# Start-up phase rework: input-tile order, pipeline step order, first z-weight loading and splitting, and a PE warm-up burst

A Trainium2 kernel in Tile, reviewed for correctness before it was run.

## The reference

~~~python
import jax, jax.numpy as jnp
from jax import lax
import numpy as np
D_MODEL = 1024
BATCH = 1
SEQ = 1024
DEPTH = 1
DEC_BATCH = 1
DEC_SEQ = 32
PAST_LEN = 512
CHUNK = 64
BAND_CHUNKS = 8
ATTN_PAST = BAND_CHUNKS * CHUNK
D_MIX = D_MODEL
SSD_WIDTH = D_MIX // 2
SSD_HEAD_DIM = 64
N_SSD_HEADS = SSD_WIDTH // SSD_HEAD_DIM
N_SSD_GROUPS = 2
HEADS_PER_GROUP = N_SSD_HEADS // N_SSD_GROUPS
D_STATE = 128
D_CONV = 4
CONV_DIM = SSD_WIDTH + 2 * N_SSD_GROUPS * D_STATE
ATTN_WIDTH = D_MIX - SSD_WIDTH
ATTN_HEAD_DIM = 64
N_ATTN_HEADS = ATTN_WIDTH // ATTN_HEAD_DIM
MAX_REL = 128
D_FF = -(-8 * D_MODEL // (3 * 256)) * 256
IN_SIZES = [SSD_WIDTH, CONV_DIM, N_SSD_HEADS, ATTN_WIDTH, ATTN_WIDTH, ATTN_WIDTH]
IN_PROJ = sum(IN_SIZES)
IN_SPLITS = [int(s) for s in np.cumsum(IN_SIZES)[:-1]]
EPS = 1e-6
NEG = -1e30
kernel_name = "hymba_ssd_chunkband_stream_step"
def rmsnorm(x, g):
    xf = x.astype(jnp.float32)
    y = xf * lax.rsqrt(jnp.mean(xf * xf, axis=-1, keepdims=True) + EPS)
    return (y * g.astype(jnp.float32)).astype(x.dtype)
def causal_conv(xbc, conv_state, w, b):
    l = xbc.shape[1]
    xpad = jnp.concatenate([conv_state.astype(xbc.dtype), xbc], axis=1)
    out = b
    for tap in range(D_CONV):
        out = out + xpad[:, tap:tap + l] * w[tap]
    return out, xpad[:, -(D_CONV - 1):]
def ssd_scan(x, dt, a, bm, cm, h0, chunk_len):
    bsz, l, nh, p = x.shape
    nc = l // chunk_len
    r = lambda t: t.reshape((bsz, nc, chunk_len) + t.shape[2:])
    x, dt, bm, cm = r(x), r(dt), r(bm), r(cm)
    da_cum = jnp.cumsum(dt * a, axis=2)
    seg = da_cum[:, :, :, None, :] - da_cum[:, :, None, :, :]
    causal = jnp.tril(jnp.ones((chunk_len, chunk_len), bool))[None, None, :, :, None]
    decay = jnp.where(causal, jnp.exp(jnp.where(causal, seg, 0.0)), 0.0)
    xdt = x * dt[..., None]
    scores = jnp.einsum('bcqhn,bcshn->bcqsh', cm, bm) * decay
    y_diag = jnp.einsum('bcqsh,bcshp->bcqhp', scores, xdt)
    decay_to_end = jnp.exp(da_cum[:, :, -1:, :] - da_cum)
    chunk_states = jnp.einsum('bcqhn,bcqh,bcqhp->bchpn', bm, decay_to_end, xdt)
    chunk_decay = jnp.exp(da_cum[:, :, -1, :])
    def step(h, inp):
        s, d = inp
        return d[:, :, None, None] * h + s, h
    h_final, h_prev = lax.scan(step, h0.astype(x.dtype),
                               (jnp.moveaxis(chunk_states, 1, 0), jnp.moveaxis(chunk_decay, 1, 0)))
    h_prev = jnp.moveaxis(h_prev, 0, 1)
    y_off = jnp.einsum('bcqhn,bchpn,bcqh->bcqhp', cm, h_prev, jnp.exp(da_cum))
    return (y_diag + y_off).reshape(bsz, l, nh, p), h_final
def ssd_group(z, xbc, dt_raw, conv_state, h0, chunk_len, conv_w, conv_b, dt_bias, a_log, d_skip, ssd_norm_g):
    xbc, new_conv = causal_conv(xbc, conv_state, conv_w, conv_b)
    xbc = jax.nn.silu(xbc)
    xs, bm, cm = jnp.split(xbc, [SSD_WIDTH, SSD_WIDTH + N_SSD_GROUPS * D_STATE], axis=-1)
    bsz, l, _ = xs.shape
    xs = xs.reshape(bsz, l, N_SSD_HEADS, SSD_HEAD_DIM)
    bm = jnp.repeat(bm.reshape(bsz, l, N_SSD_GROUPS, D_STATE), HEADS_PER_GROUP, axis=2)
    cm = jnp.repeat(cm.reshape(bsz, l, N_SSD_GROUPS, D_STATE), HEADS_PER_GROUP, axis=2)
    dt = jax.nn.softplus(dt_raw + dt_bias)
    a = -jnp.exp(a_log)
    y, h_final = ssd_scan(xs, dt, a, bm, cm, h0, chunk_len)
    y = (y + d_skip[:, None] * xs).reshape(bsz, l, SSD_WIDTH)
    y = rmsnorm(y * jax.nn.silu(z), ssd_norm_g)
    return y, new_conv, h_final
def rel_bias_lookup(rel_table, rel):
    return rel_table[:, jnp.clip(rel, -MAX_REL, MAX_REL) + MAX_REL].astype(jnp.float32)
def band_attention_prompt(q, k, v, rel_table):
    bsz, l, nh, hd = q.shape
    nc = l // CHUNK
    band = ATTN_PAST + CHUNK
    pad = ((0, 0), (ATTN_PAST, 0), (0, 0), (0, 0))
    kp, vp = jnp.pad(k, pad), jnp.pad(v, pad)
    idx = jnp.arange(nc)[:, None] * CHUNK + jnp.arange(band)[None, :]
    kb, vb = kp[:, idx], vp[:, idx]
    qc = q.reshape(bsz, nc, CHUNK, nh, hd)
    rel = jnp.arange(CHUNK)[:, None] + ATTN_PAST - jnp.arange(band)[None, :]
    bias = rel_bias_lookup(rel_table, rel)
    valid = idx >= ATTN_PAST
    s = jnp.einsum('bcqhd,bckhd->bchqk', qc, kb).astype(jnp.float32) * (ATTN_HEAD_DIM ** -0.5) + bias[None, None]
    s = jnp.where(valid[None, :, None, None, :], s, NEG)
    pr = jax.nn.softmax(s, axis=-1).astype(v.dtype)
    o = jnp.einsum('bchqk,bckhd->bcqhd', pr, vb)
    return o.reshape(bsz, l, nh * hd)
def attention_sample(q, k, v, cache_k, cache_v, rel_table):
    bsz, l, nh, hd = q.shape
    cr = cache_k.shape[1]
    kk = jnp.concatenate([cache_k.astype(k.dtype), k], axis=1)
    vv = jnp.concatenate([cache_v.astype(v.dtype), v], axis=1)
    kpos = jnp.concatenate([jnp.arange(cr) - cr, jnp.arange(l)])
    rel = jnp.arange(l)[:, None] - kpos[None, :]
    bias = rel_bias_lookup(rel_table, rel)
    s = jnp.einsum('bqhd,bkhd->bhqk', q, kk).astype(jnp.float32) * (ATTN_HEAD_DIM ** -0.5) + bias[None]
    pr = jax.nn.softmax(s, axis=-1).astype(v.dtype)
    o = jnp.einsum('bhqk,bkhd->bqhd', pr, vv)
    return o.reshape(bsz, l, nh * hd)
def layer(x, conv_state, ssm_state, cache_k, cache_v, chunk_len,
          norm_mix_g, w_in, conv_w, conv_b, dt_bias, a_log, d_skip, ssd_norm_g,
          q_norm_g, k_norm_g, rel_bias, w_out, norm_ffn_g, w_gate, w_up, w_down):
    bsz, l, _ = x.shape
    h = rmsnorm(x, norm_mix_g)
    u = h @ w_in
    z, xbc, dt_raw, q, k, v = jnp.split(u, IN_SPLITS, axis=-1)
    y_ssd, new_conv, new_ssm = ssd_group(z, xbc, dt_raw, conv_state, ssm_state, chunk_len,
                                         conv_w, conv_b, dt_bias, a_log, d_skip, ssd_norm_g)
    q = rmsnorm(q.reshape(bsz, l, N_ATTN_HEADS, ATTN_HEAD_DIM), q_norm_g)
    k = rmsnorm(k.reshape(bsz, l, N_ATTN_HEADS, ATTN_HEAD_DIM), k_norm_g)
    v = v.reshape(bsz, l, N_ATTN_HEADS, ATTN_HEAD_DIM)
    if cache_k is None:
        o = band_attention_prompt(q, k, v, rel_bias)
        keep = min(ATTN_PAST, l)
        new_k, new_v = k[:, l - keep:], v[:, l - keep:]
    else:
        o = attention_sample(q, k, v, cache_k, cache_v, rel_bias)
        new_k, new_v = k, v
    x = x + jnp.concatenate([y_ssd, o], axis=-1) @ w_out
    f = rmsnorm(x, norm_ffn_g)
    x = x + (jax.nn.silu(f @ w_gate) * (f @ w_up)) @ w_down
    return x, new_k, new_v, new_ssm, new_conv
def setup_inputs(seed: int = 0) -> dict:
    key = jax.random.key(seed)
    ks = jax.random.split(key, 24)
    f32 = jnp.float32
    cache_rows = min(ATTN_PAST, PAST_LEN)
    nrm = lambda k, shape, scale: jax.random.normal(k, shape, f32) * scale
    dt0 = jnp.exp(jax.random.uniform(ks[10], (DEPTH, N_SSD_HEADS), f32, np.log(1e-3), np.log(1e-1)))
    return {
        "x_prompt": nrm(ks[0], (BATCH, SEQ, D_MODEL), 1.0),
        "x_sample": nrm(ks[1], (DEC_BATCH, DEC_SEQ, D_MODEL), 1.0),
        "cache_attn_k": nrm(ks[2], (DEPTH, DEC_BATCH, cache_rows, N_ATTN_HEADS, ATTN_HEAD_DIM), 1.0),
        "cache_attn_v": nrm(ks[3], (DEPTH, DEC_BATCH, cache_rows, N_ATTN_HEADS, ATTN_HEAD_DIM), 1.0),
        "state_ssm": nrm(ks[4], (DEPTH, DEC_BATCH, N_SSD_HEADS, SSD_HEAD_DIM, D_STATE), 0.1),
        "state_conv": nrm(ks[5], (DEPTH, DEC_BATCH, D_CONV - 1, CONV_DIM), 1.0),
        "norm_mix_g": 1.0 + nrm(ks[6], (DEPTH, D_MODEL), 0.02),
        "w_in": nrm(ks[7], (DEPTH, D_MODEL, IN_PROJ), D_MODEL ** -0.5),
        "conv_w": nrm(ks[8], (DEPTH, D_CONV, CONV_DIM), D_CONV ** -0.5),
        "conv_b": nrm(ks[9], (DEPTH, CONV_DIM), 0.02),
        "dt_bias": dt0 + jnp.log(-jnp.expm1(-dt0)),
        "a_log": jnp.log(jax.random.uniform(ks[11], (DEPTH, N_SSD_HEADS), f32, 1.0, 16.0)),
        "d_skip": 1.0 + nrm(ks[12], (DEPTH, N_SSD_HEADS), 0.1),
        "ssd_norm_g": 1.0 + nrm(ks[13], (DEPTH, SSD_WIDTH), 0.02),
        "q_norm_g": 1.0 + nrm(ks[14], (DEPTH, ATTN_HEAD_DIM), 0.02),
        "k_norm_g": 1.0 + nrm(ks[15], (DEPTH, ATTN_HEAD_DIM), 0.02),
        "rel_bias": nrm(ks[16], (DEPTH, N_ATTN_HEADS, 2 * MAX_REL + 1), 0.1),
        "w_out": nrm(ks[17], (DEPTH, D_MIX, D_MODEL), D_MIX ** -0.5),
        "norm_ffn_g": 1.0 + nrm(ks[18], (DEPTH, D_MODEL), 0.02),
        "w_gate": nrm(ks[19], (DEPTH, D_MODEL, D_FF), D_MODEL ** -0.5),
        "w_up": nrm(ks[20], (DEPTH, D_MODEL, D_FF), D_MODEL ** -0.5),
        "w_down": nrm(ks[21], (DEPTH, D_FF, D_MODEL), D_FF ** -0.5),
    }
def reference(x_prompt, x_sample, cache_attn_k, cache_attn_v, state_ssm, state_conv,
              norm_mix_g, w_in, conv_w, conv_b, dt_bias, a_log, d_skip, ssd_norm_g,
              q_norm_g, k_norm_g, rel_bias, w_out, norm_ffn_g, w_gate, w_up, w_down):
    weights = [norm_mix_g, w_in, conv_w, conv_b, dt_bias, a_log, d_skip, ssd_norm_g,
               q_norm_g, k_norm_g, rel_bias, w_out, norm_ffn_g, w_gate, w_up, w_down]
    yp, ys = x_prompt, x_sample
    kp_l, vp_l, sp_l, cp_l, ks_l, vs_l, ss_l, cs_l = [], [], [], [], [], [], [], []
    for i in range(DEPTH):
        wl = [w[i] for w in weights]
        bp = yp.shape[0]
        zero_conv = jnp.zeros((bp, D_CONV - 1, CONV_DIM), yp.dtype)
        zero_ssm = jnp.zeros((bp, N_SSD_HEADS, SSD_HEAD_DIM, D_STATE), yp.dtype)
        yp, kp, vp, sp, cp = layer(yp, zero_conv, zero_ssm, None, None, CHUNK, *wl)
        ys, kn, vn, sn, cn = layer(ys, state_conv[i], state_ssm[i], cache_attn_k[i], cache_attn_v[i],
                                   ys.shape[1], *wl)
        kp_l.append(kp); vp_l.append(vp); sp_l.append(sp); cp_l.append(cp)
        ks_l.append(kn); vs_l.append(vn); ss_l.append(sn); cs_l.append(cn)
    k_prompt, v_prompt = jnp.stack(kp_l), jnp.stack(vp_l)
    ssm_prompt, conv_prompt = jnp.stack(sp_l), jnp.stack(cp_l)
    k_sample, v_sample = jnp.stack(ks_l), jnp.stack(vs_l)
    ssm_sample, conv_sample = jnp.stack(ss_l), jnp.stack(cs_l)
    return (yp, ys, k_prompt, v_prompt, ssm_prompt, conv_prompt, k_sample, v_sample, ssm_sample, conv_sample)
_drawn_inputs = setup_inputs
def setup_inputs(seed=0):
    import zlib
    import numpy as np
    out = dict(_drawn_inputs(seed))
    spreads = {}
    factors = {'ssd_norm_g': 4.497,
     'q_norm_g': 8.0,
     'k_norm_g': 2.987,
     'rel_bias': 8.0,
     'norm_ffn_g': 4.536}
    for name, (base, spread) in spreads.items():
        noise = np.random.default_rng([zlib.crc32(name.encode()), seed]).standard_normal(out[name].shape)
        drawn = base * np.exp(spread * noise) if base else spread * noise
        out[name] = __import__('jax').numpy.asarray(drawn.astype(out[name].dtype))
    for name, factor in factors.items():
        out[name] = (out[name] * factor).astype(out[name].dtype)
    return out
~~~

## The kernel before

This version passed the check below.

Parts that the change does not touch are left out, as marked.

~~~python
from contextlib import ExitStack
import concourse.bass as bass
import concourse.tile as tile
from concourse import mybir
from concourse.masks import make_identity
F32 = mybir.dt.float32
F32R = mybir.dt.float32r
I32 = mybir.dt.int32
BF16 = mybir.dt.bfloat16
AF = mybir.ActivationFunctionType
ALU = mybir.AluOpType
AX = mybir.AxisListType
P = 128
NT = 1056
NK = NT + 512
NTILE = 8
SB = 1024
NS = 32
G3 = 352
H = NT // 2
Q = H // 2
BIG = 1e30
EPS = 1e-6
KB = 8
NF = 22
NP = NF // 2
FC = 2
ZW = 264
X_BUFS = 6
TILES = (0, 8, 1, 2, 3, 4, 5, 6, 7)
START = "n1 n2 n3 s0 z00 n4 z01 L n5 z02 s1 z10 z11 n6 z03 z12 n7 z04 z13 n8 z05 z14 e z06 z15 z07"
SSD_PIECES = 20
QKV_UNITS = 11
WOUT_UNITS = 27
LAG = 2
OB_UNITS = range(9, 36)
def build(tc, a):
    nc = tc.nc
    PSUM = bass.MemoryType.PSUM
    DRAM = bass.MemoryType.DRAM
    top = ExitStack()
    def pool(name, bufs=1, space=None, stack=top, side=None):
        kw = dict(name=name, bufs=bufs)
        if space is not DRAM:
            kw["reuse_waits"] = "tile"
        if space is not None:
            kw["space"] = space
        if side is not None:
            kw["side"] = side
        return stack.enter_context(tc.tile_pool(**kw))
    cp = pool("cp")
    stR = ExitStack()
    cr = pool("cr", stack=stR, side="right")
    stH = ExitStack()
    hp = pool("hp", stack=stH)
    wp = pool("wp", stack=stH)
    dr = pool("dr", space=DRAM)
    stB = ExitStack()
    ps = pool("ps", space=PSUM, stack=stB)
    cnt = [0]
    def nm(s):
        cnt[0] += 1
        return f"{s}_{cnt[0]}"
    BUFS = {"mm": 2, "s": 2, "t": 2}
    def bank(tag, dt=F32):
        return ps.tile([P, 1024 if tag == "s" else 512], dt, tag=tag, bufs=BUFS[tag], name=nm("ps_" + tag))
    def pipelined(gens):
        gens = list(gens)
        live = []
        steps = []
        def step(g):
            if g is not None:
                live.insert(0, g)
            for x in list(live):
                try:
                    next(x)
                except StopIteration:
                    live.remove(x)
        for g in gens:
            steps.append(lambda g=g: step(g))
        return steps, lambda: [step(None) for _ in range(8) if live]
    def merge(*tracks):
        order = sorted(((k + 0.5) / len(tr), n, k) for n, tr in enumerate(tracks) for k in range(len(tr)))
        for _, n, k in order:
            tracks[n][k]()
    kst_d = dr.tile([8, P, NK], F32, name="kst_d")
    qst_d = dr.tile([P, 8, 2, NT], F32, name="qst_d")
    v_d = dr.tile([NT, 512], F32, name="v_d")
    bx_d = dr.tile([8, P, 384], F32, name="bx_d")
    tok_d = dr.tile([NT, 768], F32, name="tok_d")
    bc_d = dr.tile([P, 4, NT], F32, name="bc_d")
    z_d = dr.tile([NT, 512], F32, name="z_d")
    mix_d = dr.tile([2, 8, P, 4, 2, P], F32, name="mix_d")
    xa_d = dr.tile([SB, 1024], F32, name="xa_d")
    xb_d = dr.tile([SB, 1024], F32, name="xb_d")
    act_d = dr.tile([NP, P, 4, 7, 2, P], F32, name="act_d")
    asm_d = dr.tile([P, NF, NS], F32, name="asm_d")
    ident = cp.tile([P, P], F32, name="ident")
    make_identity(nc, ident)
    mhalf = cp.tile([P, 8], F32, name="mhalf")
    nc.gpsimd.memset(mhalf, -0.5)
    idr = cr.tile([P, P], F32R, name="idr")
    nc.vector.tensor_copy(idr, ident)
    xsT = cr.tile([P, KB, NS], F32, name="xsT")
    mixS = cp.tile([P, KB, NS], F32, name="mixS")
    x2s = cp.tile([P, 256], F32, name="x2s")
    def split_unit(src, eng=None, pl=wp, bufs=(3, 5, 5)):
        raw, hi, lo = (pl.tile([P, src.shape[-1]], dt, tag=tag, bufs=b, name=nm(tag))
                       for tag, dt, b in zip(("raw", "whi", "wlo"), (F32, F32R, F32R), bufs))
        nc.sync.dma_start(raw, src)
        nc.scalar.copy(out=hi, in_=raw)
        (eng or nc.gpsimd).tensor_tensor(lo, raw, hi, op=ALU.subtract)
        return raw, hi, lo
    def rsqrt(pl, ss, n, rows, cols):
        m = pl.tile([P, cols], F32, tag=f"rs_m{cols}", bufs=2, name=nm("rs_m"))[:rows]
        r = pl.tile([P, cols], F32, tag=f"rs_r{cols}", bufs=2, name=nm("rs_r"))[:rows]
        nc.gpsimd.tensor_scalar(m, ss, 1.0 / n, EPS, op0=ALU.mult, op1=ALU.add)
        nc.gpsimd.tensor_tensor(r, m, mhalf[:rows, 0:cols], op=ALU.pow)
        return r
    def bc3(v, n):
        return v.unsqueeze(2).broadcast_to([v.shape[0], v.shape[1], n])
    def mm3(ps_, lh, ll, rh, rl, start, stop):
        nc.tensor.matmul(ps_, lhsT=lh, rhs=rh, start=start, stop=False)
        nc.tensor.matmul(ps_, lhsT=lh, rhs=rl, start=False, stop=False)
        nc.tensor.matmul(ps_, lhsT=ll, rhs=rh, start=False, stop=stop)
    def feat_gemm(pb, wh, wl, rh, rl, j):
        c = slice(j * G3, (j + 1) * G3)
        for kb in range(KB):
            nc.tensor.matmul(pb[:, 0:G3], lhsT=wh[:, kb, :], rhs=rh[:, kb, c], start=(kb == 0), stop=False)
            nc.tensor.matmul(pb[:, 0:G3], lhsT=wh[:, kb, :], rhs=rl[:, kb, c], start=False, stop=False)
            nc.tensor.matmul(pb[:, 0:G3], lhsT=wl[:, kb, :], rhs=rh[:, kb, c], start=False, stop=(kb == KB - 1))
    def tok_gemm(units, pb, t, c0, n=256):
        c = slice(t * P, (t + 1) * P)
        for kb in range(KB):
            _, wh, wl = units[kb // 4]
            w = slice((kb % 4) * n, (kb % 4) * n + n)
            mm3(pb[:, c0:c0 + n], hT[:, kb, c], hL[:, kb, c], wh[:, w], wl[:, w], kb == 0, kb == KB - 1)
    def sample_rows(units, dst, n=256):
        pb = bank("t")
        for u, (raw, _, _) in enumerate(units):
            for g in range(4):
                nc.tensor.matmul(pb[32 * g:32 * g + 32, 0:n], lhsT=xsT[:, 4 * u + g, :],
                                 rhs=raw[:, g * n:(g + 1) * n], start=(u == 0), stop=(u == 1),
                                 tile_position=(0, 32 * g))
        nc.scalar.copy(out=dst, in_=pb[0:32, 0:n])
        for g in range(1, 4):
            nc.vector.tensor_tensor(dst, pb[32 * g:32 * g + 32, 0:n], dst, op=ALU.add)
    def norm_transpose(pl, x, rows, g, put, bufs=2, tb="s"):
        sq = pl.tile([P, 1024], BF16, tag="sqx", bufs=1, name=nm("sqx"))
        ss = pl.tile([P, 1], F32, tag="ss1", bufs=2, name=nm("ss"))
        nc.scalar.activation(sq[:rows], x[:rows], AF.Square, accum_out=ss[:rows])
        xn = pl.tile([P, 1024], F32, tag="xn", bufs=bufs, name=nm("xn"))
        r = rsqrt(pl, ss[:rows], 1024, rows, 1)
        nc.vector.scalar_tensor_tensor(xn[:rows], x[:rows], r, g[:rows], op0=ALU.mult, op1=ALU.mult)
        yield
        t = bank(tb)
        for j in range(KB):
            c = 512 * (j // 4) + (j % 4) * rows
            nc.tensor.transpose(t[:, c:c + rows], xn[:rows, j * P:(j + 1) * P], ident[:rows, :rows])
        put(t.rearrange("p (q c) -> p q c", q=2)[:, :, 0:4 * rows].rearrange("p q (j c) -> p q j c", j=4))
    def quads(v):
        return v.rearrange("p (q j) c -> p q j c", q=2)
    hT = hp.tile([P, KB, NT], F32R, tag="hi", name="hT_hi")
    hL = hp.tile([P, KB, NT], F32R, tag="lo", name="hT_lo")
    stQ = ExitStack()
    cq = pool("cq", stack=stQ)
    stP = ExitStack()
    px = pool("px", bufs=2, stack=stP)
    gmix = px.tile([P, 1024], F32, name="gmix", bufs=1)
    zu, zt_ = [None, None], [None, None]
    zs = [px.tile([NS, ZW], F32, tag="zs", bufs=2, name=nm("zs")) for _ in range(2)]
    def norm_tile(t):
        rows = P if t < 8 else NS
        x = px.tile([P, 1024], F32, tag="x", bufs=X_BUFS, name=nm("x"))
        nc.sync.dma_start(x[:rows], a["xp"][t * P:(t + 1) * P] if t < 8 else a["xs"])
        if t == 0:
            nc.sync.dma_start(gmix, a["gmix"].partition_broadcast(P))
        yield
        def put(tv):
            h, l = (quads(d[:, :, t * P:t * P + rows]) for d in (hT, hL))
            nc.scalar.copy(out=h, in_=tv)
            nc.vector.tensor_tensor(l, tv, h, op=ALU.subtract)
            if t == 8:
                nc.vector.tensor_copy(quads(xsT), tv)
        yield from norm_transpose(px, x, rows, gmix, put)
    def z_load(hs):
        zu[hs] = [split_unit(a["wq"][0, u]) if hs else split_unit(a["wz"][u], pl=px, bufs=(2, 2, 2)) for u in range(2)]
    def z_sample(hs):
        z = zs[hs][:, 0:256]
        sample_rows(zu[hs], zs[hs] if hs == 0 else z, ZW if hs == 0 else 256)
        if hs == 0:
            nc.vector.tensor_tensor(dtu[:NS, 8, :], zs[hs][:, 256:ZW], dtb[:NS], op=ALU.add)
        nc.scalar.activation(z, z, AF.Silu)
        nc.sync.dma_start(z_d[SB:NT, hs * 256:hs * 256 + 256], z)
    def z_tile(hs, t):
        pb = bank("mm")
        tok_gemm(zu[hs], pb, t, 0, ZW if hs == 0 else 256)
        if hs == 0:
            nc.vector.tensor_tensor(dtu[:, t, :], pb[:, 256:ZW], dtb, op=ALU.add)
        if t % 2 == 0:
            zt_[hs] = px.tile([P, 2, 256], F32, tag="zt", bufs=3, name=nm("zt"))
        nc.scalar.activation(zt_[hs][:, t % 2, :], pb[:, 0:256], AF.Silu)
        if t % 2:
            nc.sync.dma_start(
                z_d[(t - 1) * P:(t + 1) * P, hs * 256:hs * 256 + 256].rearrange("(t p) c -> p t c", p=P), zt_[hs])
    norms, norms_end = pipelined((norm_tile(t) for t in TILES))
    norms[0]()
    z_load(0)
    crow = cr.tile([P, 152], F32, name="crow")
    nc.sync.dma_start(crow, a["crow"].partition_broadcast(P))
    dtb, alog, dsk = crow[:, 0:8], crow[:, 8:16], crow[:, 16:24]
    gk = crow[:, 88:152]
    dtu = cq.tile([P, 9, 8], F32, name="dtu")
    nc.gpsimd.memset(dtu, 0.0)
    for w in START.split():
        if w[0] == "n":
            norms[int(w[1])]()
        elif w[0] == "s":
            z_sample(int(w[1]))
        elif w[0] == "z":
            z_tile(int(w[1]), int(w[2]))
        elif w[0] == "L":
            z_load(1)
        else:
            norms_end()
    gq8 = cr.tile([P, 64], F32, name="gq8")
    nc.vector.tensor_scalar_mul(gq8, crow[:, 24:88], -0.125)
    cpk = cq.tile([P, 8, 8], F32, name="cpk")
    nc.sync.dma_start(cpk, a["cpk"])
    upper = cq.tile([P, P], F32, name="upper")
    nc.gpsimd.memset(upper, 1.0)
    nc.gpsimd.affine_select(out=upper, in_=upper, pattern=[[1, P]], compare_op=ALU.is_ge, fill=0.0, base=0,
                            channel_multiplier=-1)
    lowf = cq.tile([P, P], F32, name="lowf")
    nc.gpsimd.memset(lowf, 1.0)
    nc.gpsimd.affine_select(out=lowf, in_=lowf, pattern=[[-1, P]], compare_op=ALU.is_gt, fill=0.0, base=0,
                            channel_multiplier=1)
    lowr = cq.tile([P, P], F32R, name="lowr")
    nc.vector.tensor_copy(lowr, lowf)
    dt_all = cq.tile([P, 9, 8], F32, name="dt_all")
    dA = cq.tile([P, 9, 8], F32, name="dA")
    dAh = cq.tile([P, 9, 8], F32R, name="dAh")
    dAl = cq.tile([P, 9, 8], F32R, name="dAl")
    eq = cq.tile([P, 9, 8], F32, name="eq")
    de = cq.tile([P, 9, 8], F32, name="de")
    cd = cq.tile([P, 9, 8], F32, name="cd")
    def xbc_unit(cb):
        return split_unit(a["wx"][cb])
    xunits = [xbc_unit(0)]
    z_tile(1, 6)
# ... lines 251 to 255 left out
    def bias_rows(g):
        rr = pc.tile([P, 4, 257], F32, tag="rr", bufs=1, name=nm("rr"))
        nc.sync.dma_start(rr, a["relr"][4 * g:4 * g + 4].partition_broadcast(P))
        xe = pc.tile([P, 4, 384], F32, tag="xe", bufs=1, name=nm("xe"))
        nc.gpsimd.memset(xe, 0.0)
        nc.gpsimd.tensor_tensor(xe[:, :, 127:383], rr[:, :, 0:1].broadcast_to([P, 4, 256]), rr[:, :, 0:256],
                                op=ALU.subtract)
        yield
        nc.sync.dma_start(bx_d[4 * g:4 * g + 4].rearrange("h p c -> p h c"), xe)
        yield
    def xbc_block(cb):
        _, wh, wl = xunits.pop(0)
        if cb < 7:
            xunits.append(xbc_unit(cb + 1))
        wh = wh.rearrange("p (k c) -> p k c", k=KB)
        wl = wl.rearrange("p (k c) -> p k c", k=KB)
        xr = pc.tile([P, NT + 6], F32, tag="xr", bufs=2, name=nm("xr"))
        nc.gpsimd.memset(xr[:, 0:3], 0.0)
        nc.gpsimd.tensor_copy(xr[:, 3 + SB:6 + SB], cpk[:, cb, 5:8])
        for j in range(3):
            pb = bank("mm")
            feat_gemm(pb, wh, wl, hT, hL, j)
            e = min((j + 1) * G3, SB)
            nc.scalar.copy(out=xr[:, 3 + j * G3:3 + e], in_=pb[:, 0:e - j * G3])
            if e < (j + 1) * G3:
                nc.scalar.copy(out=xr[:, 6 + SB:6 + NT], in_=pb[:, e - j * G3:G3])
        nc.sync.dma_start(a["o_cp"][:, cb, :], xr[:, SB:SB + 3])
        nc.sync.dma_start(a["o_cs"][:, cb, :], xr[:, NT + 3:NT + 6])
        xc = pc.tile([P, NT + 3], F32, tag="xc", bufs=2, name=nm("xc"))
# ... lines 285 to 293 left out
        if cb < 6:
            for q in range(3):
                n = 4 if q < 2 else 1
                rows = P if q < 2 else NS
                tb = bank("t")
                for j in range(n):
                    c0 = (4 * q + j) * P if q < 2 else SB + 3
                    nc.tensor.transpose(tb[:rows, j * P:(j + 1) * P], xc[:, c0:c0 + rows], ident)
                tt = pc.tile([P, 4, P], F32, tag="tk", bufs=2, name=nm("tk"))
                nc.scalar.copy(out=tt[:rows, 0:n, :], in_=tb[:rows, 0:n * P].rearrange("p (j c) -> p j c", j=n))
                r0 = 512 * q
                nc.sync.dma_start(
                    tok_d[r0:r0 + n * rows, cb * P:(cb + 1) * P].rearrange("(j p) c -> p j c", p=rows),
                    tt[:rows, 0:n, :])
    def dt_block():
        yield
        ones = pc.tile([P, P], F32, name="ones", bufs=1)
        nc.vector.memset(ones, 1.0)
        u = dtu
        na = pc.tile([P, 9, 8], F32, tag="dtn", bufs=1, name="dtn")
        nc.vector.scalar_tensor_tensor(na, u, -1.0, u, op0=ALU.mult, op1=ALU.min)
        e = pc.tile([P, 9, 8], F32, tag="dte", bufs=1, name="dte")
        nc.scalar.activation(e, na, AF.Exp)
        w1 = pc.tile([P, 9, 8], F32, tag="dtw", bufs=1, name="dtw")
        nc.vector.tensor_scalar(w1, e, 1.0, None, op0=ALU.add)
        ln = pc.tile([P, 9, 8], F32, tag="dtl", bufs=1, name="dtl")
        nc.scalar.activation(ln, w1, AF.Ln)
        nc.vector.tensor_scalar(na, w1, -1.0, None, op0=ALU.add)
        nc.vector.tensor_tensor(e, e, na, op=ALU.subtract)
        nc.vector.reciprocal(w1, w1)
# ... lines 324 to 328 left out
        ea = pc.tile([P, 8], F32, tag="ea", bufs=1, name="ea")
        nc.scalar.activation(ea, alog, AF.Exp)
        nc.vector.scalar_tensor_tensor(dA, dt_all, -1.0, ea.unsqueeze(1).broadcast_to([P, 9, 8]), op0=ALU.mult,
                                       op1=ALU.mult)
        nc.vector.tensor_copy(dAh, dA)
        nc.vector.tensor_tensor(dAl, dA, dAh, op=ALU.subtract)
        tb = bank("t")
        dAf = dA.rearrange("p t h -> p (t h)")
        for j, m in enumerate((upper, lowf, ones)):
            nc.tensor.matmul(tb[:, j * 72:(j + 1) * 72], lhsT=m, rhs=dAf, start=True, stop=True)
        for j, o in enumerate((eq, de, cd)):
            nc.scalar.activation(o.rearrange("p t h -> p (t h)"), tb[:, j * 72:(j + 1) * 72], AF.Exp)
    def cache_keys(hd):
        raw = pc.tile([P, 512], F32, tag="ck", bufs=2, name=nm("ck"))
        nc.sync.dma_start(raw[0:64], a["ckT"][hd])
        nc.sync.dma_start(raw[64:128], a["ckT"][hd])
        yield
        k = pc.tile([P, 512], F32R, tag="ckr", bufs=2, name=nm("ckr"))
        nc.scalar.copy(out=k, in_=raw)
        nc.vector.tensor_tensor(k[64:128], raw[64:128], k[64:128], op=ALU.subtract)
        nc.sync.dma_start(kst_d[hd, :, NT:NK], k.bitcast(F32))
    def xbc_step(cb):
# ... lines 351 to 353 left out
        yield from ck
    blocks, blocks_end = pipelined([xbc_step(0), dt_block()] + [xbc_step(cb) for cb in range(1, 4)] +
                                   [x for cb in range(4, 6) for x in (bias_rows(cb - 4), xbc_step(cb))] +
                                   [xbc_step(cb) for cb in range(6, 8)])
    def qk_pair(raw, tp, rows, g, hs, is_k):
        nt = raw.shape[1]
        r3 = raw.rearrange("p t h d -> p (t h) d")
        sq = p1.tile([P, 512], F32, tag="sq", bufs=1, name=nm("sq"))
        s3 = sq[:rows, 0:nt * 256].rearrange("p (h d) -> p h d", d=64)
        nc.scalar.activation(s3, r3, AF.Square)
        ss = p1.tile([P, 8], F32, tag="ss8", name=nm("ss8"))
        nc.vector.tensor_reduce(ss[:rows, 0:4 * nt], s3, axis=AX.X, op=ALU.add)
        r = rsqrt(p1, ss[:rows, 0:4 * nt], 64, rows, 4 * nt)
        nc.vector.tensor_tensor(r3, r3, bc3(r, 64), op=ALU.mult)
        nc.vector.tensor_tensor(r3, r3, g[:rows].unsqueeze(1).broadcast_to([rows, 4 * nt, 64]), op=ALU.mult)
        hc = slice(hs * 256, hs * 256 + 256)
        if is_k:
            if nt == 1:
                nc.sync.dma_start(a["o_ks"][:, hc], raw.rearrange("p t h d -> p (t h d)"))
            elif tp >= 2:
                nc.sync.dma_start(a["o_kp"][(tp - 2) * 256:(tp - 1) * 256, hc].rearrange("(t p) c -> p t c", p=P),
                                  raw.rearrange("p t h d -> p t (h d)"))
        il = p1.tile([P, 8, 2, 64], F32R, tag="il", name=nm("il"))
        nc.scalar.copy(out=il[:rows, 0:4 * nt, 0, :], in_=r3)
        nc.gpsimd.tensor_tensor(il[:rows, 0:4 * nt, 1, :], r3, il[:rows, 0:4 * nt, 0, :], op=ALU.subtract)
        yield
        st = p1.tile([P, 4, 2 * P], F32R, tag="st", name=nm("st"))
        sf = st.bitcast(F32)
        hd = slice(4 * hs, 4 * hs + 4)
        for k in range(nt):
            tb = bank("t", F32R)
            for j in range(4):
                nc.tensor.transpose(tb[:, j * rows:(j + 1) * rows],
                                    il[:rows, 4 * k + j, :, :].rearrange("p a d -> p (a d)"), idr[:rows, :rows])
            tv = tb[:, 0:4 * rows].rearrange("p (j c) -> p j c", j=4)
            nc.scalar.copy(out=st[:, :, k * rows:(k + 1) * rows], in_=tv)
        c0, n = (2 * tp * P, 2 * P) if nt == 2 else (SB, NS)
        if is_k:
# ... lines 392 to 396 left out
    class Slot:
        def __init__(self, hs, kind):
            self.hs, self.kind = hs, kind
        def load(self):
            self.rs = p1.tile([NS, 1, 4, 64], F32, tag="smp", bufs=2, name=nm("smp"))
            self.units = [split_unit(a["wq"][1 + 3 * self.hs + self.kind, u]) for u in range(2)]
            sample_rows(self.units, self.rs.rearrange("p t h d -> p (t h d)"))
        def piece(self, tp):
            hs, kind = self.hs, self.kind
            hc = slice(hs * 256, hs * 256 + 256)
            if tp == 4:
                rw, rows = self.rs, NS
            else:
                pb = bank("mm")
                for k in range(2):
                    tok_gemm(self.units, pb, 2 * tp + k, 256 * k)
                rw, rows = p1.tile([P, 2, 4, 64], F32, tag="raw", name=nm("rw")), P
                nc.scalar.copy(out=rw.rearrange("p t h d -> p (t h d)"), in_=pb)
            if tp == 2 and self.next:
                self.next.load()
            if kind:
                yield from qk_pair(rw, tp, rows, gk if kind == 1 else gq8, hs, kind == 1)
                return
            rf = rw.rearrange("p t h d -> p t (h d)")
            if tp == 4:
                nc.sync.dma_start(v_d[SB:NT, hc], rf[:, 0, :])
                nc.sync.dma_start(a["o_vs"][:, hc], rf[:, 0, :])
            else:
                pt_ = "(t p) c -> p t c"
                nc.sync.dma_start(v_d[tp * 256:(tp + 1) * 256, hc].rearrange(pt_, p=P), rf)
                if tp >= 2:
                    nc.sync.dma_start(a["o_vp"][(tp - 2) * 256:(tp - 1) * 256, hc].rearrange(pt_, p=P), rf)
    slots = [Slot(hs, kind) for hs in range(2) for kind in range(3)]
    for n, sl in enumerate(slots):
        sl.next = slots[n + 1] if n < 5 else None
    slots[0].load()
    pieces, pieces_end = pipelined([sl.piece(tp) for sl in slots for tp in (4, 0, 1, 2, 3)])
    merge(blocks, pieces[:1])
    blocks_end()
# ... lines 436 to 438 left out
    gssd = p3.tile([P, 512], F32, name="gssd", bufs=1)
    nc.sync.dma_start(gssd, a["gssd"].partition_broadcast(P))
    def v3(x_):
        return x_.rearrange("p (h d) -> p h d", h=8)
    def ssd_chunk(c):
        rows = P if c < 8 else NS
        xb = p3.tile([P, 768], F32, tag="xb", name=nm("xb"))
        bc = p3.tile([P, 4, P], F32, tag="bc", name=nm("bc"))
        zz = p3.tile([P, 512], F32, tag="zz", name=nm("zz"))
# ... lines 448 to 456 left out
        for d in (dAh, dAl):
            for g in range(2):
                dm = p3.tile([P, 4, P], F32R, tag="dm", bufs=4, name=nm("dm"))
                for k in range(4):
                    nc.scalar.activation(dm[:, k, :], upper, AF.Copy, scale=d.bitcast(F32)[:, c, 4 * g + k:4 * g + k + 1])
                dms.append(dm)
        yield
        sg = bank("s")
        for w in range(2):
            for g in range(2):
                nc.tensor.matmul(sg[:, g * 512:(g + 1) * 512], lhsT=lowr,
                                 rhs=dms[2 * w + g].rearrange("p h q -> p (h q)"), start=(w == 0), stop=(w == 1))
        e = p3.tile([P, 8, P], F32, tag="e", name=nm("e"))
        nc.scalar.activation(e.rearrange("p h q -> p (h q)"), sg, AF.Exp)
        gb = bank("t")
        for g in range(2):
            nc.tensor.matmul(gb[:, g * P:(g + 1) * P], lhsT=bc[:, g, :], rhs=bc[:, 2 + g, :], start=True, stop=True)
        gm = p3.tile([P, 2, P], F32, tag="gm", bufs=1, name=nm("gm"))
        nc.vector.tensor_tensor(gm, gb[:, 0:256].rearrange("p (g q) -> p g q", g=2),
                                upper.unsqueeze(1).broadcast_to([P, 2, P]), op=ALU.mult)
        for g in range(2):
            eg = e[:, 4 * g:4 * g + 4, :]
            (nc.vector if g else nc.gpsimd).tensor_tensor(eg, eg, gm[:, g, :].unsqueeze(1).broadcast_to([P, 4, P]), op=ALU.mult)
        xdt = p3.tile([P, 512], F32, tag="xdt", name=nm("xdt"))
        nc.vector.tensor_tensor(v3(xdt), v3(xs), bc3(dt_all[:, c, :], 64), op=ALU.mult)
        xde = p3.tile([P, 512], F32, tag="xde", bufs=1, name=nm("xde"))
        nc.gpsimd.tensor_tensor(v3(xde), v3(xdt), bc3(de[:, c, :], 64), op=ALU.mult)
        xd = p3.tile([P, 512], F32, tag="xd", name=nm("xd"))
# ... lines 485 to 487 left out
        if c == 8:
            st_in = p3.tile([P, 512], F32, tag="h", name=nm("h"))
            nc.sync.dma_start(st_in, a["h0T"])
        else:
            st_in = states[c - 1]
        sb = bank("s")
        for g in range(2):
            nc.tensor.matmul(sb[:, g * 256:(g + 1) * 256], lhsT=xb[:, 512 + g * P:512 + (g + 1) * P],
                             rhs=xde[:, g * 256:(g + 1) * 256], start=True, stop=True)
        y = p3.tile([P, 512], F32, tag="y", name=nm("y"))
        st_out = p3.tile([P, 512], F32, tag="h", name=nm("h"))
        states[c] = st_out
        if st_in is None:
            nc.vector.tensor_copy(st_out, sb[:, 0:512])
        else:
            for g in range(2):
                nc.tensor.matmul(sb[:, 512 + g * 256:512 + (g + 1) * 256], lhsT=bc[:, 2 + g, :],
                                 rhs=st_in[:, g * 256:(g + 1) * 256], start=True, stop=True)
            nc.vector.tensor_tensor(v3(st_out), v3(st_in), bc3(cd[:, c, :], 64), op=ALU.mult)
            nc.vector.tensor_tensor(st_out, sb[:, 0:512], st_out, op=ALU.add)
# ... lines 508 to 511 left out
        yield
        yb = bank("t")
        for h in range(8):
            nc.tensor.matmul(yb[:, h * 64:(h + 1) * 64], lhsT=e[:, h, :], rhs=xdt[:, h * 64:(h + 1) * 64],
                             start=True, stop=True)
        nc.vector.tensor_tensor(y, yb, xd, op=ALU.add)
        nc.vector.tensor_tensor(y, y, zz, op=ALU.mult)
        ss = p3.tile([P, 1], F32, tag="ssy", name=nm("ssy"))
# ... lines 520 to 522 left out
        yield
        tb = bank("t")
        for j in range(4):
            nc.tensor.transpose(tb[:, j * rows:(j + 1) * rows], y[:rows, j * P:(j + 1) * P], ident[:rows, :rows])
        tv = tb[:, 0:4 * rows].rearrange("p (j c) -> p j c", j=4)
        if c == 8:
            nc.vector.tensor_copy(mixS[:, 0:4, :], tv)
        else:
            yt = p3.tile([P, 4, 2, P], F32R, tag="yt", bufs=1, name=nm("yt"))
            nc.scalar.copy(out=yt[:, :, 0, :], in_=tv)
            nc.vector.tensor_tensor(yt[:, :, 1, :], tv, yt[:, :, 0, :], op=ALU.subtract)
            nc.sync.dma_start(mix_d[0, c], yt.bitcast(F32))
    states = {-1: None}
    chunks, chunks_end = pipelined([ssd_chunk(c) for c in range(9)])
    merge(pieces[1:SSD_PIECES], chunks + [lambda: None])
    chunks_end()
    stS.close()
# ... lines 540 to 542 left out
    def load_pair(pair):
        ks, kc, bias = [], [], []
        vcol = slice(pair * P, (pair + 1) * P)
        for h in range(2):
            hd = 2 * pair + h
            k = pa.tile([P, NT], F32R, tag="k", bufs=3, name=nm("k"))
            nc.sync.dma_start(k.bitcast(F32), kst_d[hd, :, 0:NT])
            b = pa.tile([P, 640], F32, tag="bias", bufs=3, name=nm("bias"))
            nc.gpsimd.memset(b[:, 0:384], 0.0)
            nc.gpsimd.memset(b[64:128, 0:64], BIG)
            nc.sync.dma_start(b[:, 384:640], bass.AP(bx_d.tensor, bx_d.offset + hd * P * 384 + 127, [[383, P], [1, 256]]))
            nc.gpsimd.memset(b[0:64, 576:640], BIG)
            ks.append(k)
            bias.append(b)
        v = pa.tile([P, 8, P], F32, tag="v", bufs=2, name=nm("v"))
        nc.sync.dma_start(v, v_d[0:SB, vcol].rearrange("(t p) c -> p t c", p=P))
        return ks, v, bias
    def load_cache(pair):
        kc = []
        vcol = slice(pair * P, (pair + 1) * P)
        for h in range(2):
            k = pa.tile([P, 512], F32R, tag="kc", bufs=2, name=nm("kc"))
            nc.sync.dma_start(k.bitcast(F32), kst_d[2 * pair + h, :, NT:NK])
            kc.append(k)
        vc = pa.tile([P, 4, P], F32, tag="vc", bufs=1, name=nm("vc"))
        nc.sync.dma_start(vc, a["cv"][:, vcol].rearrange("(t p) c -> p t c", p=P))
        vn = pa.tile([NS, P], F32, tag="vn", bufs=1, name=nm("vn"))
        nc.sync.dma_start(vn, v_d[SB:NT, vcol])
        return kc, vc, vn
    def attn_unit(i, pair, pd):
        ks, v, bias = pd
# ... lines 574 to 595 left out
        qt = pa.tile([P, 2, 2, P], F32R, tag="q", bufs=2, name=nm("q"))
        nc.sync.dma_start(qt.bitcast(F32)[:, :, :, 0:nq], qst_d[:, 2 * pair:2 * pair + 2, :, i * P:i * P + nq])
        prs, pts = [], []
        for h in range(2):
            sp = bank("s")
            c0 = 512 - nf
            if nf:
                for w in range(2):
                    nc.tensor.matmul(sp[:nq, c0:512], lhsT=qt[:, h, w, 0:nq], rhs=fars[h], start=(w == 0),
                                     stop=(w == 1))
            for kk, o in nears[h]:
                for w in range(2):
                    nc.tensor.matmul(sp[:nq, 512 + o:512 + o + kk.shape[1]], lhsT=qt[:, h, w, 0:nq], rhs=kk,
                                     start=(w == 0), stop=(w == 1))
            pr = pa.tile([P, 640], F32, tag="pr", bufs=4, name=nm("pr"))
            st_ = pa.tile([P, 8], F32, tag="st8", bufs=4, name=nm("st8"))
# ... lines 612 to 616 left out
            nc.vector.reciprocal(st_[:nq, 2:3], st_[:nq, 1:2])
            nc.vector.tensor_scalar(pr[:nq, 0:ntot], pr[:nq, 0:ntot], st_[:nq, 2:3], None, op0=ALU.mult)
            prs.append(pr)
        yield
        n4 = min(nb, 4)
        for h in range(2):
            tb = bank("t")
            for j in range(n4):
                nc.tensor.transpose(tb[:nkeys[j], j * nq:(j + 1) * nq], prs[h][:nq, off[j]:off[j + 1]],
                                    ident[:nq, :nq])
            pt = pa.tile([P, 512], F32, tag="pt", bufs=4, name=nm("pt"))
            nc.scalar.copy(out=pt[:, 0:n4 * nq], in_=tb[:, 0:n4 * nq])
            pts.append(pt)
        if nb > 4:
            last = bank("t")
            for h in range(2):
                nc.tensor.transpose(last[:nkeys[4], h * nq:(h + 1) * nq], prs[h][:nq, off[4]:off[5]], ident[:nq, :nq])
        if nb > 4:
            pl_ = pa.tile([P, 256], F32, tag="ptl", bufs=1, name=nm("ptl"))
            nc.vector.tensor_copy(pl_[:nkeys[4], 0:2 * nq], last[:nkeys[4], 0:2 * nq])
        yield
        ob = bank("mm" if 9 * pair + i % 8 in OB_UNITS else "t")
        for j in range(nb):
            for h in range(2):
                rhs = pts[h][:nkeys[j], j * nq:(j + 1) * nq] if j < 4 else pl_[:nkeys[j], h * nq:(h + 1) * nq]
                nc.tensor.matmul(ob[64 * h:64 * h + 64, 0:nq], lhsT=vs[j][:nkeys[j], 64 * h:64 * h + 64], rhs=rhs,
                                 start=(j == 0), stop=(j == nb - 1), tile_position=(0, 64 * h))
        if i == 8:
            nc.vector.tensor_copy(mixS[:, 4 + pair, :], ob[:, 0:nq])
        else:
            ot = pa.tile([P, 2, P], F32R, tag="ot", bufs=2, name=nm("ot"))
# ... lines 648 to 664 left out
    def wout_tile(half, t):
        units = wunits[half]
        m = pw.tile([P, 4, 2, P], F32R, tag="mx", bufs=2, name=nm("mx"))
        nc.sync.dma_start(m.bitcast(F32), mix_d[half, t])
        rows = slice(t * P, (t + 1) * P)
        x = pw.tile([P, 1024], F32, tag="x2", bufs=2, name=nm("x2"))
# ... lines 671 to 684 left out
    ORDER = (0, 1, 2, 3, 8, 4, 5, 6, 7)
    LAST = (8, 0, 1, 2, 3, 4, 5, 6, 7)
# ... lines 687 to 701 left out
    gffn = pw.tile([P, 1024], F32, name="gffn", bufs=1)
    nc.sync.dma_start(gffn, a["gffn"].partition_broadcast(P))
    fA = hp.tile([P, 2, KB, H], F32R, tag="hi", name="fA")
    fR = hp.tile([P, KB, 2, H], F32, tag="lo", name="fR")
    def put_half(kb, half, c, tv):
# ... lines 707 to 713 left out
        nc.scalar.copy(out=quads(r) if kb.step is None else r, in_=tv)
    def half_sums(c, eng):
        r11, r21, r12, r22 = (fR[:, 4 * k:4 * k + 4, h, c] for h in range(2) for k in range(2))
        eng.tensor_tensor(r12, r22, r12, op=ALU.subtract)
        eng.tensor_tensor(r11, r12, r11, op=ALU.add)
        eng.tensor_tensor(r21, r21, r11, op=ALU.subtract)
    def sample_norm():
        tmp = pw.tile([P, 1024], F32, tag="x2", bufs=2, name="x2S")
# ... lines 722 to 725 left out
        s32 = pw.tile([P, 32], F32, name="s32", bufs=1)
# ... lines 727 to 730 left out
        ssS = pw.tile([P, 1], F32, name="ssS", bufs=1)
# ... lines 732 to 735 left out
        sS = pw.tile([P, 1], F32, name="sS", bufs=1)
# ... lines 737 to 787 left out
    def wide():
        return pv.tile([P, 1024], F32, tag="w", bufs=4, name=nm("ps_w"))
# ... lines 790 to 793 left out
    T2, T1, T3, B22, T4 = (tq.tile([P, 2, 4, H], F32R, name=n) for n in ("T2", "T1", "T3", "B22", "T4"))
    r11, r21, r12, r22 = (fR[:, 4 * k:4 * k + 4, h, :] for h in range(2) for k in range(2))
    def split_T(t, src):
        nc.scalar.copy(out=t[:, 0], in_=src)
        nc.vector.tensor_tensor(t[:, 1], src, t[:, 0], op=ALU.subtract)
# ... lines 799 to 806 left out
    sc = hp.tile([P, KB * NT], F32, tag="lo", name="sc")
    piece = [sc[:, n * H:(n + 1) * H] for n in range(16)]
    def prep(which, n):
        r1, r2 = (wp.tile([P, 1024], F32, tag="raw", bufs=3, name=nm("raw")) for _ in range(2))
# ... lines 811 to 813 left out
        X, V, U, W = ([wp.tile([P, 1024], F32R, tag=tag, bufs=5, name=nm(tag)) for tag in ("whi", "wlo")]
                      for _ in range(4))
        def split(t, src):
            w = src.shape[-1]
            nc.scalar.copy(out=t[0][:, 0:w], in_=src)
# ... lines 819 to 866 left out
    turn = [0]
    def keep(n, q, src):
        turn[0] ^= 1
        hi, lo = (piece[12 + 2 * turn[0] + k][:, 0:512] for k in range(2))
# ... lines 871 to 899 left out
    def load_raw(n, pl, bufs):
        raws[n] = [pl.tile([P, 1024], F32, tag="raw", bufs=bufs, name=nm("raw")) for _ in range(2)]
        for k in range(2):
            nc.sync.dma_start(raws[n][k], a["wd"][2 * n + k])
    def next_slot():
        k = b_turn[0]
        b_turn[0] += 1
        if k < 5:
            b_slots.append([wp.tile([P, 1024], F32R, tag=tag, bufs=5, name=nm(tag)) for tag in ("whi", "wlo")])
        return b_slots[k % 9]
    def sample_down(n, pb, act):
# ... lines 911 to 915 left out
        nc.vector.tensor_tensor(x2s, pb[:, 0:256], x2s, op=ALU.add)
    def split_to(t, src):
        nc.scalar.copy(out=t[0], in_=src)
        nc.vector.tensor_tensor(t[1], src, t[0], op=ALU.subtract)
    def prep_first(n):
        r1, r2 = raws[n]
        if n < 3:
            c_slots.append(wp.tile([P, 1024], F32, tag="raw", bufs=3, name=nm("raw")))
        c = c_slots[n % 3].bitcast(F32R)
        W = [c[:, 0:512], c[:, 512:1024]]
# ... lines 926 to 929 left out
    def prep_rest(n):
        r1, r2 = raws.pop(n)
        V, X, U = (next_slot() for _ in range(3))
# ... lines 933 to 967 left out
    Z = [pd.tile([P, 4, 512], F32, name=f"Z{k}") for k in range(7)]
    asm = pd.tile([P, NF, NS], F32, name="asm")
# ... lines 970 to 972 left out
    at_slots.append(pd.tile([P, 7 * 2 * P], F32R, name="at5"))
    at_turn[0] = 4
    sd = hp.tile([P, KB * NT], F32R, tag="lo", name="sd")
    while len(b_slots) < 5:
        b_slots.append([wp.tile([P, 1024], F32R, tag=tag, bufs=5, name=nm(tag)) for tag in ("whi", "wlo")])
    for k in range(4):
        b_slots.append([sd[:, 2048 * k + 1024 * x:2048 * k + 1024 * (x + 1)] for x in range(2)])
    def bank1():
        return pz.tile([P, 512], F32, tag="z", bufs=8, name=nm("ps_z"))
    def residual(tp, rows, cols, z):
        x = pd.tile([P, 512], F32, tag="res", bufs=1, name=nm("res"))
# ... lines 984 to 992 left out
    def down_tile(m):
# ... lines 994 to 997 left out
        def product(q, name):
# ... lines 999 to 1003 left out
            return pb
        def add(o, x, y, eng=nc.vector):
            eng.tensor_tensor(o, x, y, op=ALU.add)
        def store(v, rows, cols):
# ... lines 1008 to 1066 left out
_OUTS = [
# ... lines 1068 to 1112 left out
def kernel(**inputs):
# ... lines 1114 to 1119 left out
    for k, v in ins.items():
        arrays[f"in_{k}_dram"] = v
        aps[k] = nc.dram_tensor(f"in_{k}_dram", v.shape, mybir.dt.from_np(v.dtype), kind="ExternalInput").ap()
    for n, (k, shape) in enumerate(_OUTS):
        aps[k] = nc.dram_tensor(f"out_{n}_dram", shape, F32, kind="ExternalOutput").ap()
# ... lines 1125 to 1129 left out
~~~

## The change

The change shortens the time before the first useful matmuls. Token tile 1 moves ahead of the sample tile, older pipeline stages are emitted before newer ones, and the z projection starts after two normalised tiles. The first two z-weight units are split into high and low parts on VectorE, with the second one loaded after the second token tile. Twelve throwaway matmuls on the identity keep TensorE busy while the first loads arrive.

~~~diff
--- before.py
+++ after.py
@@ -26,10 +26,10 @@
 NP = NF // 2
 FC = 2
 ZW = 264
 X_BUFS = 6
-TILES = (0, 8, 1, 2, 3, 4, 5, 6, 7)
-START = "n1 n2 n3 s0 z00 n4 z01 L n5 z02 s1 z10 z11 n6 z03 z12 n7 z04 z13 n8 z05 z14 e z06 z15 z07"
+TILES = (0, 1, 8, 2, 3, 4, 5, 6, 7)
+START = "n1 n2 z00 n3 z01 n4 s0 L n5 z02 s1 z10 z11 n6 z03 z12 n7 z04 z13 n8 z05 z14 e z06 z15 z07"
 SSD_PIECES = 20
 QKV_UNITS = 11
 WOUT_UNITS = 27
 LAG = 2
@@ -63,15 +63,15 @@
         return f"{s}_{cnt[0]}"
     BUFS = {"mm": 2, "s": 2, "t": 2}
     def bank(tag, dt=F32):
         return ps.tile([P, 1024 if tag == "s" else 512], dt, tag=tag, bufs=BUFS[tag], name=nm("ps_" + tag))
-    def pipelined(gens):
+    def pipelined(gens, oldest_first=False):
         gens = list(gens)
         live = []
         steps = []
         def step(g):
             if g is not None:
-                live.insert(0, g)
+                live.insert(len(live) if oldest_first else 0, g)
             for x in list(live):
                 try:
                     next(x)
                 except StopIteration:
@@ -103,13 +103,13 @@
     nc.vector.tensor_copy(idr, ident)
     xsT = cr.tile([P, KB, NS], F32, name="xsT")
     mixS = cp.tile([P, KB, NS], F32, name="mixS")
     x2s = cp.tile([P, 256], F32, name="x2s")
-    def split_unit(src, eng=None, pl=wp, bufs=(3, 5, 5)):
+    def split_unit(src, eng=None, pl=wp, bufs=(3, 5, 5), cast=nc.scalar.copy):
         raw, hi, lo = (pl.tile([P, src.shape[-1]], dt, tag=tag, bufs=b, name=nm(tag))
                        for tag, dt, b in zip(("raw", "whi", "wlo"), (F32, F32R, F32R), bufs))
         nc.sync.dma_start(raw, src)
-        nc.scalar.copy(out=hi, in_=raw)
+        cast(out=hi, in_=raw)
         (eng or nc.gpsimd).tensor_tensor(lo, raw, hi, op=ALU.subtract)
         return raw, hi, lo
     def rsqrt(pl, ss, n, rows, cols):
         m = pl.tile([P, cols], F32, tag=f"rs_m{cols}", bufs=2, name=nm("rs_m"))[:rows]
@@ -174,8 +174,9 @@
         x = px.tile([P, 1024], F32, tag="x", bufs=X_BUFS, name=nm("x"))
         nc.sync.dma_start(x[:rows], a["xp"][t * P:(t + 1) * P] if t < 8 else a["xs"])
         if t == 0:
             nc.sync.dma_start(gmix, a["gmix"].partition_broadcast(P))
+            nc.sync.dma_start(crow, a["crow"].partition_broadcast(P))
         yield
         def put(tv):
             h, l = (quads(d[:, :, t * P:t * P + rows]) for d in (hT, hL))
             nc.scalar.copy(out=h, in_=tv)
@@ -183,9 +184,11 @@
             if t == 8:
                 nc.vector.tensor_copy(quads(xsT), tv)
         yield from norm_transpose(px, x, rows, gmix, put)
     def z_load(hs):
-        zu[hs] = [split_unit(a["wq"][0, u]) if hs else split_unit(a["wz"][u], pl=px, bufs=(2, 2, 2)) for u in range(2)]
+        zu[hs] = [split_unit(a["wq"][0, u]) for u in range(2)]
+    def z_first(u):
+        return split_unit(a["wz"][u], nc.vector, px, (2, 2, 2), nc.vector.tensor_copy)
     def z_sample(hs):
         z = zs[hs][:, 0:256]
         sample_rows(zu[hs], zs[hs] if hs == 0 else z, ZW if hs == 0 else 256)
         if hs == 0:
@@ -202,20 +205,24 @@
         nc.scalar.activation(zt_[hs][:, t % 2, :], pb[:, 0:256], AF.Silu)
         if t % 2:
             nc.sync.dma_start(
                 z_d[(t - 1) * P:(t + 1) * P, hs * 256:hs * 256 + 256].rearrange("(t p) c -> p t c", p=P), zt_[hs])
-    norms, norms_end = pipelined((norm_tile(t) for t in TILES))
+    crow = cr.tile([P, 152], F32, name="crow")
+    norms, norms_end = pipelined((norm_tile(t) for t in TILES), oldest_first=True)
     norms[0]()
-    z_load(0)
-    crow = cr.tile([P, 152], F32, name="crow")
-    nc.sync.dma_start(crow, a["crow"].partition_broadcast(P))
+    warm = bank("mm")
+    for _ in range(12):
+        nc.tensor.matmul(warm, lhsT=idr, rhs=idr.unsqueeze(1).broadcast_to([P, 4, P]), start=True, stop=True)
+    zu[0] = [z_first(0)]
     dtb, alog, dsk = crow[:, 0:8], crow[:, 8:16], crow[:, 16:24]
     gk = crow[:, 88:152]
     dtu = cq.tile([P, 9, 8], F32, name="dtu")
     nc.gpsimd.memset(dtu, 0.0)
     for w in START.split():
         if w[0] == "n":
             norms[int(w[1])]()
+            if w[1] == "1":
+                zu[0].append(z_first(1))
         elif w[0] == "s":
             z_sample(int(w[1]))
         elif w[0] == "z":
             z_tile(int(w[1]), int(w[2]))
~~~

## The check

The check is the build for the chip, then a run in the instruction-level simulator with its race detector on. The run must end, and the outputs must be finite and agree with the reference within bounds. The ways it can end:

A. it passes
B. a data race: two accesses to the same memory (SBUF, PSUM or DRAM) that nothing orders, a PSUM bank conflict among them
C. a semaphore race: a wait that different increments can meet, or an increment or clear that is not ordered with a wait and can change what the wait sees
D. deadlock or hang: instructions wait on each other for ever, whether the build finds the cycle, the simulator stops, or the run times out
E. NaN or inf turns up in an output or on the way
F. wrong values: finite, but they differ from the reference by more than the check allows
G. a read of memory that was never written or still holds another tile's data, or an access out of bounds
H. the build refuses the kernel: no space, an operand or instruction that the hardware rules do not allow, or a check of the builder such as low-precision accumulation
I. the chip stops the program with an error

## The review, before the run

**Readiness of `hT`, `hL` and `xsT` (riskiest).** `norm_tile` has three stages: load, normalise, then transpose with `put`. Generator k therefore finishes at step k+2. With `oldest_first=True`, `live.insert(len(live), g)` appends, and the loop over `list(live)` still advances each generator once per step.

With `TILES = (0, 1, 8, 2, ...)` the trace of finished tiles is:
- n2 finishes tile 0, then `z00`.
- n3 finishes tile 1, then `z01`.
- n4 finishes tile 8, including `xsT`, then `s0`.
- n5 finishes tile 2, then `z02`, `s1`, `z10`, `z11`.
- n6 finishes tile 3, then `z03`, `z12`.
- n7 finishes tile 4, then `z04`, `z13`.
- n8 finishes tile 5, then `z05`, `z14`.
- `e` finishes tiles 6 and 7, then `z06`, `z15`, `z07`.

Every consumer follows its producer in program order, so Tile sees a true dependency. The set of z and s tokens is unchanged, so no tile is dropped.

**z weights.** `zu[0] = [z_first(0)]` is set before the loop, and `zu[0].append(z_first(1))` runs after n1. Only n1 matches `w[1] == "1"`. The first user, `z00`, comes after n2, so `units[kb // 4]` finds both units. `sample_rows` also gets both, giving `start` at u=0 and `stop` at u=1. The pool depths are (2, 2, 2), room for the two units that are live until `s0`. `z_load` is now called only with 1 and still fetches `wq[0, u]`.

**`crow`.** The tile is created before `norms[0]()`. That call issues its DMA inside `norm_tile(0)` through the closure. `dtb`, `alog`, `dsk` and `gk` are taken before the loop, and the first reader is `z00`. The `dtu` memset still precedes every write to `dtu`.

**Warm-up bank.** `bank("mm")` is [128, 512] F32, exactly one 2 KiB bank. `rhs` is 4 × 128 = 512 columns and the contraction is 128. `idr` is written by `nc.vector.tensor_copy(idr, ident)` before use and is genuinely F32R.

Each matmul has `start=True, stop=True`, so no old PSUM is accumulated, and nothing reads the result. `mm` has two slots: warm takes one, `z00` the other, and `z01` waits only for the warm matmuls. Later groups open with their own `start`, which clears the bits, as the Trainium skill's PSUM page describes.

The doubtful point is form. The output is 2-D while `rhs` is 3-D with a zero step, and the visible code flattens its operands elsewhere. A strict shape comparison would refuse it; a comparison of free sizes would not. The zero step cannot be flattened into one dimension, but an access pattern can carry it.

**VectorE split.** `cast(out=hi, in_=raw)` now calls `nc.vector.tensor_copy` with keywords, whereas the existing uses shown are positional. The `out`/`in_` names match the convention of the other builders. F32 to F32R on VectorE already serves `dAh`, and an F32R subtract already serves `dAl` and `hL`. The residual is taken from the actual `hi`, so the split stays accurate whichever engine rounds. All operands start at partition 0.

**Slots and deadlock.**
- `xn` has two slots. Each step now emits the transpose of tile k before the normalisation of k+1, so at most two are live.
- `ss1`, `rs_m1` and `rs_r1` also have two slots and one new use per step.
- `x` has six slots and at most about two are pending in code order.
- `s` banks are drained by `put` before the next transposes but one.
- `zt` allocation and store order is the same sequence as before, with three slots.
- No cycle appears among these tags or with the sync-queue loads.

**Space.** There are no new SBUF tiles. PSUM remains 2 + 4 + 2 = 8 banks.

**Numerics.** The arithmetic, gains and epsilon are unchanged; only the schedule and the splitting engine move.

**Races.** Tile places all waits. The change adds no raw semaphore and no hand-built address.

**Least trust:** the warm-up `nc.tensor.matmul(warm, lhsT=idr, rhs=idr.unsqueeze(1).broadcast_to([P, 4, P]), ...)`, for operand-form checks at build.

Chances: A 84%, B 2%, C 1%, D 3%, E 1%, F 2%, G 1%, H 5%, I 1%.

Forecast: A.

## The result

The version passed the check. It also gave the right result on a Trainium2 chip.

## Which parts matter

Each of these was run through the same check:

- the change without its part at lines 111 to 178 (from `nc.scalar.copy(out=hi, in_=raw)`) of the kernel before: was refused by the build ("  line 1131, in kernel: with tile.TileContext(nc, schedule_with_timeline_sim=True) as tc:")

## Why

**Stage order.** A norm generator has two yields, so it runs as load, normalise, then transpose with `put`, and finishes two steps after its own.
- `norms[0]()` loads tile 0.
- n1 normalises tile 0 and loads tile 1.
- n2 finishes tile 0, so `z00` reads written columns of `hT` and `hL`.
- n3 finishes tile 1 before `z01`.
- n4 finishes tile 8, so `xsT` is written before `s0`.
- n5 to n8 finish tiles 2 to 5, and `e` drains tiles 6 and 7 before `z06`, `z15` and `z07`.

`live.insert(len(live) if oldest_first else 0, g)` changes only the order inside a step, not the step in which a generator ends. One token too early would break this: `z00` after n1, or `s0` after n3, would be traced before the write it needs (not run).

**The constants row.** The change deletes the old load of `crow` after `z_load(0)`. The new line under `if t == 0:` in `norm_tile` is now its only visible load. The tile is created before `norms[0]()`, and that call issues the DMA, ahead of the `dtb` read in `z_tile`.

The partial run concerns this place. By count, lines 111 to 178 cover two edits: the line `cast(out=hi, in_=raw)` and the new `crow` load. Without them the build refused the kernel at `with tile.TileContext(nc, schedule_with_timeline_sim=True) as tc:`. The old load stays deleted in that variant, so `crow` is read but never written. Tile gives a tile its slot at its first write, which makes this the likely reason. The quoted line gives a place and no cause, and the two edits were not dropped separately. The restored ScalarE cast is an unlikely cause, because the kernel before used it for the same tiles.

**Weight units.** `zu[0] = [z_first(0)]` comes before the loop, and the append runs only at n1. `z00`, after n2, finds both units for `units[kb // 4]`. Depth (2, 2, 2) holds exactly these two, so nothing is recycled. An append after `z00` would leave `units[1]` missing (not run).

**Warm-up bank.** `warm` takes one of the two `mm` slots and is exactly one 2 KiB bank. `idr` is written by `nc.vector.tensor_copy(idr, ident)`, and Tile orders the matmuls after that write. All twelve use `start=True, stop=True`, and nothing reads the result. `z00` takes the other slot, and `z01` can take the warm slot once the matmuls end. Each later visible group in an `mm` bank opens with `start` on its first matmul (`kb == 0` in `tok_gemm` and `feat_gemm`, `j == 0` in `attn_unit`), so no warm-up value enters its sum. The passing build accepts the 2-D output with the 3-D, zero-step `rhs`.

**Slots.** In code order the transposes of one tile now precede the normalisation of the next, so the two `xn` slots have room. The x tile is last read one step after its load, well within six slots.

**Numerics.** `lo` is the difference of `raw` and the actual `hi`, so the pair still represents the weight if VectorE and ScalarE round differently. Subtracting a `hi` made elsewhere would lose that (not run).

**Not settled.** The exact build error of the partial version is not shown. Neither the warm-up nor the oldest-first order was removed alone. No timing is shown, so whether the change makes the kernel faster is open.

## On a chip

A simulator pass alone leaves open what earlier kernels left in PSUM and how real engine timing falls. The result reports a right answer on a Trainium2 chip, and the code opens every visible accumulation group with `start`, which by the Trainium skill's page "PSUM — Partial Sum Buffer" clears the written bits of the bank and quadrants concerned. Whether the twelve matmuls actually raise the PE clock is shown by nothing here.

## The review in hindsight

The forecast was right. The deciding step was the token-by-token trace from "n2 finishes tile 0, then `z00`" to "`e` finishes tiles 6 and 7", which puts every producer before its consumer under the new tile order.

The `crow` paragraph also checked the right place: it followed the tile through the closure to its DMA and on to its first reader, `z00`. It did not say that the old load was deleted, which leaves this line as the only visible writer. The partial run is consistent with that dependence, although its error text does not name `crow`.

The largest single share of the doubt, 5% on H, went to the operand form of the warm-up matmul. That could not be closed from the visible code, since no other matmul there uses a broadcast `rhs`. A small chance on H was a fair way to carry it, and the build accepted the form. The slot and bank counts agree with the pass.

## What to carry to other kernels

When a load moves into a pipelined generator, check that exactly one writer remains and that the step containing it runs before the first reader; here the change without its new load and one other edit no longer built. When tiles or stages are reordered, list which tile finishes at which step and compare every consumer token with that list. For throwaway matmuls, check that their bank fits the pool, that nothing reads it, and that the next group in that bank starts by clearing the written bits.
